# Two-layer trunk with attention, convolution and a 32-expert mixture of experts

A Trainium2 kernel in Tile, and a series of changes to it. Each change is traced through the code, then its result is given.

Each of two layers runs attention, a gated convolution and a routed mixture of 32 experts, with weights streamed from HBM by DMAs on the SP queue through `ring` and `k4` tiles. The experts go by in eight quads of two pairs. `quad` returns ten steps (`onehot`, `weights` and eight gathers) that build `xg` and `ws`, and `pair` computes gate, up and down products and returns row adders that scatter the result into `xT` (layer 0) or `xo` (layer 1). Row adders of one pair and gather steps of the next quad are issued inside the following `pair` call by `burst(0)` to `burst(3)`, while `man()` keeps TensorE, VectorE and ScalarE in code order. Waits between engines follow the recorded reads and writes of each tile, and a tile takes a slot of its tag at its first write.

## The inputs

The reference program's inputs, by name, type and shape:

~~~text
x: float32 [1, 256, 1024]
c: float32 [1, 1024]
ctx: float32 [1, 256, 1024]
c_ctx: float32 [1024]
norm1_g: float32 [2, 1024]
norm2_g: float32 [2, 1024]
w_mod: float32 [2, 1024, 6144]
b_mod: float32 [2, 6144]
w_in: float32 [2, 1024, 1792]
q_norm_g: float32 [2, 64]
k_norm_g: float32 [2, 64]
conv_w: float32 [2, 31, 1, 256]
conv_b: float32 [2, 256]
conv_ln_g: float32 [2, 256]
conv_ln_b: float32 [2, 256]
sink: float32 [2, 6]
w_out: float32 [2, 1024, 1024]
w_group: float32 [2, 1024, 4]
b_group: float32 [2, 4]
w_expert: float32 [2, 1024, 32]
b_expert: float32 [2, 32]
w_gate: float32 [2, 32, 1024, 512]
w_up: float32 [2, 32, 1024, 512]
w_down: float32 [2, 32, 512, 1024]
final_g: float32 [1024]
~~~

## The kernel

This version passes the check below. Parts that the changes do not touch are left out, as marked.

~~~python
from contextlib import ExitStack
import numpy as np
import concourse.bass as bass
import concourse.tile as tile
from concourse import mybir
from concourse.bass import ds
from concourse._compat import with_exitstack
F32 = mybir.dt.float32
F32R = mybir.dt.float32r
BF = mybir.dt.bfloat16
I32 = mybir.dt.int32
AF = mybir.ActivationFunctionType
OP = mybir.AluOpType
AX = mybir.AxisListType
ET = mybir.EngineType
PSUM = bass.MemoryType.PSUM
D = 1024
KC = D // 128
SEQ = 256
DEPTH = 2
HD = 64
NG, EPG, NE = 4, 8, 32
DE = 512
CONV_W = 31
PAD = CONV_W // 2
CAP = 64
EPS = 1e-6
SCALE = HD ** -0.5
NEG = -1.0e30
@with_exitstack
def trunk(ctx: ExitStack, tc: tile.TileContext, t_in, rope, out, cfg):
# ... lines 32 to 35 left out
    ring = ctx.enter_context(tc.tile_pool(name="ring", bufs=1))
    per = ctx.enter_context(tc.tile_pool(name="per", bufs=1))
    sm = ctx.enter_context(tc.tile_pool(name="sm", bufs=2))
    rt = ctx.enter_context(tc.tile_pool(name="rt", bufs=1))
    k4 = ctx.enter_context(tc.tile_pool(name="k4", bufs=cfg["k4"]))
    k2 = {t: ctx.enter_context(tc.tile_pool(name="k2" + t, bufs=n)) for t, n in cfg["k2"].items() if t != "a"}
    ps2 = ctx.enter_context(tc.tile_pool(name="ps2", bufs=2, space=PSUM))
    ps1 = ctx.enter_context(tc.tile_pool(name="ps1", bufs=4, space=PSUM))
    ctx.enter_context(tc.manual_schedule(engines={ET.SP}))
    def K4(name, shape=(128, 1024), dt=F32):
        return k4.tile(list(shape), dt, tag="k4", name=name)
    def K2(name, shape=(128, 512), dt=F32, tag="t"):
        t = k2[tag].tile([shape[0], 256 if tag == "m" else 512], dt, tag="k2" + tag, name=name)
        n = int(np.prod(shape[1:]))
        t = t[:, :n]
        if len(shape) == 3:
            t = t.rearrange("p (a b) -> p a b", a=shape[1])
        elif len(shape) == 4:
            t = t.rearrange("p (a b c) -> p a b c", a=shape[1], b=shape[2])
        return t
    def P2(name, dt=F32):
        return ps2.tile([128, 2, 512], dt, tag="p2", name=name)
    def P1(name, dt=F32):
        return ps1.tile([128, 512], dt, tag="p1", name=name)
    turn = [0]
    def slot(name):
        turn[0] += 1
        return ring.tile([128, 2048], F32, tag=f"ring{turn[0] % cfg['ring']}", name=name)
    def load_k(src, name):
        f = src.shape[1]
        t = slot(name)
        v = t[:, :src.shape[0] // 128 * f].rearrange("p (k f) -> p k f", f=f)
        sp.dma_start(v, src.rearrange("(k p) f -> p k f", p=128))
        return v
    def load_k4(src, name):
        v = K4(name, (128, src.shape[0] // 128, src.shape[1]))
        sp.dma_start(v, src.rearrange("(k p) f -> p k f", p=128))
        return v
    def load_rows(rows, name):
        t = slot(name)
        v = t[:, :rows.shape[1] * rows.shape[2]].rearrange("p (k f) -> p k f", f=rows.shape[2])
        sp.dma_start(v, rows)
        return v
    def load_rows_two(srcs, name):
        vs = [slot(name).rearrange("p (k f) -> p k f", f=512) for _ in srcs]
        for b in range(2):
            for v, src in zip(vs, srcs):
                sp.dma_start(v[:, 2 * b:2 * b + 2], src[:, 2 * b:2 * b + 2])
        return [lambda k, v=v: v[:, k] for v in vs]
    def load_two(srcs, name):
        vs = [slot(name).rearrange("p (k f) -> p k f", f=512) for _ in srcs]
        for b in range(2):
            for v, src in zip(vs, srcs):
                sp.dma_start(v[:, 2 * b:2 * b + 2], src[256 * b:256 * b + 256].rearrange("(k p) f -> p k f", p=128))
        return [lambda k, v=v: v[:, k] for v in vs]
# ... lines 91 to 99 left out
    ident = per.tile([128, 128], F32, name="ident")
    ve.tensor_scalar(ident, jp, 0.0, None, op0=OP.is_equal)
    identr = per.tile([128, 128], F32R, name="identr")
    ve.tensor_copy(identr, ident)
    identb = per.tile([128, 128], BF, name="identb")
    ve.tensor_copy(identb, ident)
    tri = per.tile([128, 128], BF, name="tri")
    ve.tensor_scalar(tri, jp, 0.0, None, op0=OP.is_gt)
    onesb = per.tile([128, 128], BF, name="onesb")
    ve.memset(onesb, 1.0)
    ones = per.tile([128, 1], F32, name="ones")
    ve.memset(ones, 1.0)
    onesc = per.tile([128, 128], F32, name="onesc")
    ve.memset(onesc, 1.0 / 256)
    masks = per.tile([128, 2, 128], BF, name="masks")
# ... lines 115 to 118 left out
    i64 = per.tile([128, 64], F32, name="i64")
    ve.tensor_copy(i64, i64i)
    sli = per.tile([128, 1], I32, name="sli")
    gp.iota(sli[0:64], pattern=[[0, 1]], base=1, channel_multiplier=1)
    gp.iota(sli[64:128], pattern=[[0, 1]], base=1, channel_multiplier=1)
    slotid = per.tile([128, 1], F32, name="slotid")
# ... lines 125 to 128 left out
    i32 = per.tile([128, 2, 32], F32, name="i32")
    ve.tensor_copy(i32, i32i)
    eid, gid = i32[:, 0], i32[:, 1]
    half = per.tile([128, 2], F32, name="half")
# ... lines 133 to 137 left out
    i16 = per.tile([128, 16], F32, name="i16")
    ve.tensor_copy(i16, i16i)
    thr = per.tile([32, 8], F32, name="thr")
    ve.tensor_scalar(thr, i64[:32, :8], float(CAP), None, op0=OP.mult)
    upto = per.tile([32, 32], F32, name="upto")
# ... lines 143 to 161 left out
    rope_t = per.tile([128, 2, 2, 64], F32, name="rope")
    gp.dma_start(rope_t, rope)
    def bcast_load(t, src, n):
        gp.dma_start(t, bass.AP(tensor=src.tensor, offset=src.offset, ap=[[0, 128], [1, n]]))
    gqk = per.tile([128, DEPTH, 2, 64], F32, name="gqk")
    rb = per.tile([128, DEPTH, 36], F32, name="rb")
    sinkb = per.tile([128, DEPTH, 6], F32, name="sinkb")
# ... lines 169 to 174 left out
    negsink = per.tile([128, DEPTH, 3, 2], F32, name="negsink")
    gp.tensor_scalar(negsink, sinkb.rearrange("p l (h j) -> p l j h", h=2), -1.0, None, op0=OP.mult)
    def sqrt_table(after):
        sc.activation(sm.tile([128, 1], F32, name="warm"), after[:, 0:1], AF.Sqrt, scale=0.0)
# ... lines 179 to 183 left out
    scT = per.tile([128, KC, 32], F32, name="scT")
# ... lines 185 to 188 left out
    va = per.tile([128, 128], F32, name="va")
    ve.tensor_copy(va, pv[:, 0:128])
    xT = per.tile([128, KC, 512], F32, name="xT")
    ssq0 = per.tile([128, 4], F32, name="ssq0")
# ... lines 193 to 204 left out
    vb = per.tile([128, 12], F32, name="vb")
    cw_ = per.tile([128, 124], F32, name="cw")
    cw = cw_.rearrange("p (l t h) -> p l t h", l=DEPTH, h=2)
    def conv_vectors():
        p = P1("pv23")
        pe.transpose(p[:, 0:12], vec3, ident[:12, :12])
        pe.transpose(p[:, 128:252], vec2, ident[:124, :124])
        sc.copy(vb, p[:, 0:12])
        sc.copy(cw_, p[:, 128:252])
    mod = [per.tile([128, 6, KC, 2], F32, name=f"mod{l}") for l in range(DEPTH)]
    amod = [per.tile([128, 2, KC, 2], F32, name=f"amod{l}") for l in range(DEPTH)]
    pick = ident.rearrange("p (q r) -> p q r", r=32)[:, :, 0:2]
    def mod_load(l, m, c0, nc, load=load_k):
# ... lines 218 to 222 left out
        def compute(two=False, eng=gp, between=None, p=None):
# ... lines 224 to 250 left out
            if m in (1, 4):
                g = va[:, 16 * (m == 4) + 8 * l + c0:16 * (m == 4) + 8 * l + c0 + nc]
                A = amod[l][:, m // 4, c0:c0 + nc]
# ... lines 254 to 256 left out
    todo = [(0, m) for m in range(2, 6)] + [(1, m) for m in range(6)]
    def fill(two=False):
        if todo:
            f = mod_load(*todo.pop(0), 0, 8)
            with tc.high_priority(offset=-cfg["fpri"]):
                f(two)
    def finish_mods(l, m):
        while todo and todo[0] <= (l, m):
            fill()
    def rstd(ssq, n, cnt, name):
        v = sm.tile([128, n], F32, name=name + "v")
        ve.tensor_scalar(v, ssq, 1.0 / cnt, EPS, op0=OP.mult, op1=OP.add)
        s = sm.tile([128, n], F32, name=name + "s")
        sc.activation(s, v, AF.Sqrt)
        r = sm.tile([128, n], F32, name=name + "r")
        ve.reciprocal(r, s)
        u = sm.tile([128, n], F32, name=name + "u")
# ... lines 274 to 277 left out
    def row_bcast(p, r, n):
        for i in range(n):
            pe.transpose(p[:, 128 * i:128 * i + 128], r[:, i:i + 1].to_broadcast([128, 128]), ident)
# ... lines 281 to 295 left out
        def scale(k):
            t = ts[k]
            for s in range(2):
                sl = slice(256 * s, 256 * s + 256)
                sc.activation(hs[k // 2][:, k % 2, sl], t[:, sl], AF.Identity, bias=mod[l][:, 0, k, s:s + 1])
# ... lines 301 to 308 left out
    def split_w(w, n, name, tag="w", eng=None):
        h = K2(name + "h", (128, n), F32R, tag)
        sc.copy(h, w)
        lo = K2(name + "l", (128, n), F32R, tag)
        (eng or cfg_eng("wl")).tensor_tensor(lo, w, h.bitcast(F32), op=OP.subtract)
        return h, lo
    class Splits:
        def __init__(self, w, n, chunks=range(KC), ahead=2, tag="w"):
            self.w, self.n, self.todo, self.made, self.tag = w, n, list(chunks), [], tag
            for _ in range(ahead):
                self.more()
        def more(self):
            if self.todo:
                self.made.append(split_w(self.w(self.todo.pop(0)), self.n, "w", self.tag))
        def next(self):
            self.more()
            return self.made.pop(0)
    def cfg_eng(key):
        pool = cfg.get(key, "v")
        count[key] = count.get(key, -1) + 1
        return {"v": ve, "g": gp}[pool[count[key] % len(pool)]]
    count = {}
    sums, ss1 = [], []
    def square(k, nt):
        q = K2("sq")
        sc.activation(q[:, :nt], xT[:, k, :nt], AF.Square)
        return q
    def sum_tokens(p, part, n_tile, first, last_):
        for i in range(n_tile):
            pe.matmul(p[:, i:i + 1], part[:, 128 * i:128 * i + 128], ones, start=first and i == 0, stop=last_ and i == n_tile - 1)
    def sum_squares(n_tile, name):
        p = P1(name)
        for j, a in enumerate(sums):
            sum_tokens(p, a, n_tile, j == 0, j == len(sums) - 1)
        sums.clear()
        return p[:, :n_tile]
# ... lines 345 to 355 left out
    def heads_of(ap):
        return ap.rearrange("p (h d) -> p h d", d=64)
    def head_rstd(views, nh, name):
        n = len(views)
        s = sm.tile([128, n, nh], F32, name=name + "s")
# ... lines 361 to 367 left out
    def layer(l):
        last = l == DEPTH - 1
        NT = 2 if last else 4
        N = 128 * NT
        NS = NT // 2
# ... lines 373 to 376 left out
        wr = rt.tile([128, KC, 64], F32, name="wr")
# ... lines 378 to 381 left out
        def passes(k, wh, wl):
            return ((wh, hH), (wh, hL), (wl, hH))
# ... lines 384 to 391 left out
        def load_u(j):
            wu.append(load_k4(w[256 * j:256 * j + 256, 640:1152], "wU"))
# ... lines 394 to 405 left out
        gpool = conv_pools.enter_context(tc.tile_pool(name=f"gpool{l}", bufs=1))
        k2["a"] = conv_pools.enter_context(tc.tile_pool(name=f"k2a{l}", bufs=cfg["k2"]["a"]))
        gpad = gpool.tile([128, 2, 2, SEQ + 2 * PAD], F32, name="gpad")
# ... lines 409 to 424 left out
        def product_u(pu, k, parts):
            for b in range(2):
                for n, (ww, hh) in enumerate(passes(k, *parts)):
                    pe.matmul(pu[:, b], ww[:, 128 * b:128 * b + 128], hh(k, 0, N), start=k == 0 and n == 0,
                              stop=k == KC - 1 and n == 2)
# ... lines 430 to 440 left out
        def mul_to(k):
            while muls and muls[0] <= k:
                h_mul(muls.pop(0))
        cf = cfg["fill"][l]
        cv = cfg["cv"][l]
        def product_kv(k, wh, wl, tiles=range(4)):
            for i in tiles:
                for n, (ww, hh) in enumerate(passes(k, wh, wl)):
                    pe.matmul(pk[i], hh(k, 128 * i, 128), ww, start=k == 0 and n == 0, stop=k == KC - 1 and n == 2)
            if l > 0 and k in cf[0]:
                fill(True)
# ... lines 452 to 457 left out
            def modulation(i, work=None):
                first[i](eng=ve, between=work, p=(pm[:, 0, 128 * (i % 4):128 * (i % 4) + 128], pm[:, 1, 16 * i:16 * i + 16]))
# ... lines 460 to 466 left out
            def splits(k):
                sk[k] = split_w(wKV(k), 512, "w", eng=ve)
                su[k] = split_u(k, 0)
# ... lines 470 to 499 left out
        V = K4("V", (128, 4, 256))
# ... lines 501 to 517 left out
        def conv(n):
            for m, t in taps[:n]:
                tap(m, t)
            del taps[:n]
# ... lines 522 to 574 left out
        def query_rstd():
            r = head_rstd(q0, 6, f"rq{NT}")
            for i in range(NT):
                ve.tensor_tensor(q0[i], q0[i], r[:, i, :, None].to_broadcast([128, 6, 64]), op=OP.mult)
                gp.tensor_tensor(q0[i], q0[i], gqk[:, l, 0, None, :].to_broadcast([128, 6, 64]), op=OP.mult)
# ... lines 580 to 660 left out
        def unit(g, j, i):
            nb = 1 if i < 2 else 2
            S = P2("S")
            for b in range(nb):
                for h in range(2):
# ... lines 666 to 668 left out
                    pe.matmul(o, q, kH[g][:, h, ks], start=True, stop=False)
                    pe.matmul(o, q, kL[g][:, h, ks], start=False, stop=not masked)
                    if masked:
                        pe.matmul(S[:, h, 128 - 128 * i:256 - 128 * i], identb, masks[:, i], start=False, stop=True)
            n = 2 * nb
            mx = sm.tile([128, 4], F32, name="mx")[:, :n]
            ve.tensor_reduce(mx, S.rearrange("p h (b k) -> p (h b) k", b=nb), axis=AX.X, op=OP.max)
            nm = sm.tile([128, 4], F32, name="nm")[:, :n]
# ... lines 677 to 682 left out
            P = K4("P", (128, 2, 512))
            lsum = sm.tile([128, 4], F32, name="lsum")[:, :n]
# ... lines 685 to 690 left out
            if g == 1:
                es = sm.tile([128, 4], F32, name="es")[:, :n]
# ... lines 693 to 696 left out
            rl = sm.tile([128, 4], F32, name="rl")[:, :n]
            ve.reciprocal(rl, lsum)
            PT = K4("PT", (128, 2, 512))
# ... lines 700 to 722 left out
            ve.tensor_tensor(qT[g](3 + j, 128 * i, nq), rs, mh.bitcast(F32), op=OP.subtract)
        conv(len(taps))
        n = 0
        for g in range(2):
            for j in range(3):
                for i in range(2 if last else 3):
                    unit(g, j, i)
                    if later:
                        later.pop(0)()
                    n += 1
                    if n in cf[4]:
                        fill()
        conv_norm()
        conv_pools.close()
        def mixed(c):
            if c in (3, 4):
                return cH[:, c - 3, :N], cL[:, c - 3, :N]
            g, j = c // 5, c % 5
            return qT[g](j, 0, N), qT[g](3 + j, 0, N)
        def chunked(a):
            return a.rearrange("t (a p k) -> t a k p", a=2, k=4)
        def bcast_row(m, s, name, of=lambda a: a):
            t = K4(name)
            p = P2(name)
            for k in range(KC):
                pe.transpose(p[:, k // 4, (k % 4) * 128:(k % 4) * 128 + 128],
                             mod[l][:, m, k, s:s + 1].to_broadcast([128, 128]), ident)
            t_ = t if of is not chunked else t.rearrange("t (a k p) -> t a k p", a=2, k=4)
            sc.copy(t_, of(p.rearrange("p a b -> p (a b)")))
            return t
        def router_bias():
# ... lines 754 to 756 left out
            c2 = sm.tile([2, 64], F32, name="c2")
            sc.copy(c2, p[0:2, :64])
            cb = rt.tile([128, 2, 36], F32, name="cb")
# ... lines 760 to 768 left out
        def load_wo(oh):
# ... lines 770 to 777 left out
            sp.dma_start(t[1][:, 0, :], src[512:640, cols])
            return lambda c: t[c // 4][:, c % 4, :]
        order = (0, 1, 2, 5, 6, 7, 3, 4)
        def product(po, o4, c, w):
            mh, ml = mixed(c)
            for n, (ww, mm) in enumerate(((w[0], mh), (w[0], ml), (w[1], mh))):
                pe.matmul(po, ww[:, 128 * o4:128 * o4 + 128], mm, start=c == order[0] and n == 0, stop=c == order[-1] and n == 2)
        NB = NT // 2
        nn = 128 * NB
        U = lambda k, c0, n: uT[k // 2][:, k % 2, c0:c0 + n]
        sq_ = {}
        def residual(o, po):
# ... lines 790 to 795 left out
            if o % 2 == 0:
                uT.append(K4("uT", (128, 2, 512)))
            for s in range(NS):
                sl = slice(256 * s, 256 * s + 256)
                sc.activation(uT[-1][:, o % 2, sl], xT[:, o, sl], AF.Identity, scale=amod[l][:, 1, o, s:s + 1])
        def logits(k):
            for hf in range(2):
                pe.matmul(pl[64 * hf:64 * hf + 64, :nn], wrA[hf % NS][:, k, :], xT[:, k, nn * hf:nn * hf + nn],
                          start=k == 0, stop=k == KC - 1)
        wo = [load_wo(0), load_wo(1)]
        pp2 = [P2("pwo"), P2("pwo")]
        pre = {}
        def gate_up(m, a, e, pr):
            return (wgate_d, wup_d)[m][l, 2 * pr + e][512 * a:512 * a + 512].rearrange("(p k) f -> p k f", k=4)
        def down(a, e, pr):
            return wdown_d[l, 2 * pr + e][256 * a:256 * a + 256].rearrange("(k p) d -> p k d", p=128)
        def down_half(h, e, pr):
            return wdown_d[l, 2 * pr + e][:, 512 * h:512 * h + 512].rearrange("(k p) d -> p k d", p=128)
        keys = [(p, m, a, e) for p in range(2) for m in range(3) for a in range(2) for e in range(2)]
        def weights_of(pr, m, a, e):
            return down(a, e, pr) if m == 2 else gate_up(m, a, e, pr)
        def preload():
            key = keys.pop(0)
            pre[key] = load_rows(weights_of(*key), "wp")
        def preload_k4():
            key = keys.pop(0)
            src = weights_of(*key)
            n = src.shape[1] // 2
            t = []
            for b in range(2):
                v = K4("wp", (128, n, src.shape[2]))
                sp.dma_start(v, src[:, n * b:n * b + n])
                t.append(v)
            pre[key] = t
        if cfg["xs"]:
            key = keys.pop(cfg["xk"])
            src = weights_of(*key)
            xs = extra.enter_context(tc.tile_pool(name=f"xs{l}", bufs=1)).tile([128, *src.shape[1:]], F32, name="xs")
            sp.dma_start(xs, src)
            pre[key] = xs
        late_mod = mod_load(*todo.pop(0), 0, 8) if todo else None
        for _ in range(cfg["ring"]):
            preload()
        def first_half(cs):
            for c in cs:
                w = split_w(wo[0](c), 512, "w")
                for o in range(4):
                    product(pp2[o // 2][:, o % 2, :N], o, c, w)
        first_half(order[:6])
        cb = router_bias()
        po_ = [P1("pwo") for _ in range(4)]
        for i in range(cfg["wo1"]):
            w = split_w(wo[1](order[i]), 512, "w")
            for o in range(4):
                product(po_[o][:, :N], o, order[i], w)
        first_half(order[6:])
        late = {}
        for c in order[cfg["wo1"]:]:
            t = K4("wo2", (128, 2, 512), F32R)
            sc.copy(t[:, 0], wo[1](c))
# ... lines 856 to 860 left out
        for s in range(NS):
            t = K2("wrA", (128, KC, 64))
            gp.tensor_tensor(t, wr, amod[l][:, 1, :, s, None].to_broadcast([128, KC, 64]), op=OP.mult)
            wrA.append(t)
        Brow = []
        for c in order[cfg["wo1"]:4]:
            for o in range(4):
                product(po_[o][:, :N], o, c, late[c])
        for i in range(4):
            residual(i, pp2[i // 2][:, i % 2])
        Brow.append(bcast_row(3, 0, "Brow", chunked))
        pl = P2("pl")[:, 0]
        for o in range(4):
# ... lines 874 to 876 left out
            for i in range(4):
                product(po_[o][:, :N], o, order[4 + i], late[order[4 + i]])
            if o == 0 and NS > 1:
                Brow.append(bcast_row(3, 1, "Brow", chunked))
            if o < 3:
                logits(o)
# ... lines 883 to 897 left out
        def tokens(t):
# ... lines 899 to 902 left out
            p = p.rearrange("p a b -> p (a b)")
            rows = lambda a: a.rearrange("t (a k p) -> t a k p", a=2, k=4)
            for a in range(2):
                ve.scalar_tensor_tensor(rows(h)[:, a], chunked(p)[:, a], r2[:, t:t + 1], rows(Brow[t // 2])[:, a],
                                        op0=OP.mult, op1=OP.add)
            sc.copy(hH[t], h)
            (ve if t in cfg["hv"] else gp).tensor_tensor(hL[t], h, hH[t].bitcast(F32), op=OP.subtract)
        for t in range(NT // 2):
            tokens(t)
# ... lines 912 to 916 left out
        lg = rt.tile([128, 4, 36], F32, name="lg")[:, :NT]
# ... lines 918 to 922 left out
        def T(name, n):
            i = used.setdefault(name, len(used))
            return tmp[i // 4][:, i % 4, :NT, :n]
        def T1(name):
            return rt.tile([128, 4], F32, name=name)[:, :NT]
        bc = lambda a, n: a[:, :, None].to_broadcast([128, NT, n])
        row = lambda a, n: a[:, None, :].to_broadcast([128, NT, n])
        glog, elog = lg[:, :, 0:4], lg[:, :, 4:36]
        gmx = T1("gmx")
        ve.tensor_reduce(gmx, glog, axis=AX.X, op=OP.max)
        xo = []
        def own_rows():
            for t in range(2):
                xo.append(K4("xo"))
                p = P2("xot")
                for k in range(KC):
# ... lines 939 to 962 left out
        if last:
            g2r = own_rows()
        for _ in range(cfg["pre"][l] - 2):
            preload_k4()
        if last:
            for i in range(cfg["prex"]):
                key = keys.pop(0)
                src = weights_of(*key)
                v = xT[:, 4 * i:4 * i + 4].rearrange("p k f -> p (k f)").rearrange("p (k f) -> p k f", f=src.shape[2])
# ... lines 972 to 982 left out
        selb = rt.tile([128, 4, 32], BF, name="selb")[:, :NT]
        ve.tensor_copy(selb, sel)
        def keep_warm(n):
            if n:
                p = P1("warm")
                for _ in range(n):
                    pe.matmul(p, identr, hH[0][:, 0:512], start=True, stop=True)
        keep_warm(cfg["kw"][l][0])
        pp = P1("pp")
        for t in range(NT):
# ... lines 993 to 996 left out
        pos = rt.tile([128, 4, 32], F32, name="pos")[:, :NT]
        ve.scalar_tensor_tensor(pos, pp[:, :32 * NT].rearrange("p (t e) -> p t e", e=32), 1.0, sel, op0=OP.add, op1=OP.mult)
        keep_warm(cfg["kw"][l][1])
        def expert_weights():
            ge = T("ge", 4)
            ve.tensor_tensor(ge, glog, bc(gmx, 4), op=OP.subtract)
            sc.activation(ge, ge, AF.Exp)
            e2 = T1("e2")
            ve.tensor_tensor(e2, m2, m1, op=OP.subtract)
            sc.activation(e2, e2, AF.Exp)
            gval = T1("gval")
            ve.tensor_reduce(gval, ge, axis=AX.X, op=OP.add)
            ve.reciprocal(gval, gval)
            w1 = T1("w1")
            ve.tensor_scalar(w1, e2, 1.0, None, op0=OP.add)
            ve.reciprocal(w1, w1)
            ve.tensor_tensor(w1, w1, gval, op=OP.mult)
            w2 = T1("w2")
            ve.tensor_tensor(w2, w1, e2, op=OP.mult)
            wt = rt.tile([128, 4, 32], F32, name="wt")[:, :NT]
            ve.tensor_tensor(wt, s1, bc(w1, 32), op=OP.mult)
            ve.tensor_tensor(s2, s2, bc(w2, 32), op=OP.mult)
            ve.tensor_tensor(wt, wt, s2, op=OP.add)
            whl = rt.tile([128, 4, 32, 2], F32R, name="whl")[:, :NT]
            ve.tensor_copy(whl[:, :, :, 0], wt)
            ve.tensor_tensor(whl[:, :, :, 1], wt, whl[:, :, :, 0].bitcast(F32), op=OP.subtract)
            cnt = rt.tile([32, 1], F32, name="cnt")
            ve.tensor_copy(cnt, pp[:32, 128:129])
            ppt = P1("ppt")
            for t in range(NT):
                pe.transpose(ppt[:32, 128 * t:128 * t + 128], pos[:, t, :], ident)
            posT = K2("posT", (32, 512), F32R)
            sc.copy(posT[:, :N], ppt[:32, :N])
            return wt, whl, cnt, posT
        def row_adders(YH, YL, oht, new=P1):
            def d_major(o):
                pc = new("pc")
                pe.matmul(pc, YH[:, 128 * o:128 * o + 128], oht, start=True, stop=False)
                pe.matmul(pc, YL[:, 128 * o:128 * o + 128], oht, start=False, stop=True)
                for s in range(2):
                    sl = slice(256 * s, 256 * s + 256)
                    ve.scalar_tensor_tensor(xT[:, o, sl], pc[:, sl], mod[l][:, 5, o, s:s + 1], xT[:, o, sl],
                                            op0=OP.mult, op1=OP.add)
            def t_major(t, hf):
                pc = new("pc")
                o_, sl = oht[:, 128 * t:128 * t + 128], slice(512 * hf, 512 * hf + 512)
                pe.matmul(pc, o_, YH[:, sl], start=True, stop=False)
                pe.matmul(pc, o_, YL[:, sl], start=False, stop=True)
                ve.tensor_tensor(xo[t][:, sl], xo[t][:, sl], pc, op=OP.add)
            if last:
                return [lambda t=t, hf=hf: t_major(t, hf) for hf in range(2) for t in range(2)]
            return [lambda o=o: d_major(o) for o in range(KC)]
        def y_tiles():
            return K4("YH", (128, 1024), F32R), K4("YL", (128, 1024), F32R), K4("Yg") if last else None
        def split_y(py, h, rows, tiles):
            YH, YL, y = tiles
            sl = slice(512 * h, 512 * h + 512)
            py = py[:rows]
            if last:
                ve.tensor_tensor(y[:rows, sl], py, g2r[:rows, sl], op=OP.mult)
                py = y[:rows, sl]
            sc.copy(YH[:rows, sl], py)
            ve.tensor_tensor(YL[:rows, sl], py, YH[:rows, sl].bitcast(F32), op=OP.subtract)
        def quad(qd):
            OH = K4("OH", (128, 4, 4, 64), F32R)
            xg = [K4("xg", (128, KC, 128)) for e in range(2)]
            ws = sm.tile([128, 2], F32, name="ws")
            cur = {}
            def onehot():
                n = NT // 2 if qd == 0 else NT
                for t in range(0, NT, n):
                    ve.tensor_tensor(OH[:, t:t + n], pos[:, t:t + n, 4 * qd:4 * qd + 4, None].to_broadcast([128, n, 4, 64]),
                                     i64[:, None, None, :].to_broadcast([128, n, 4, 64]), op=OP.is_equal)
            def gather(k):
                if k % 2 == 0:
                    cur["p"] = P1("pg")
                p = cur["p"]
                dst = p[:, 256 * (k % 2):256 * (k % 2) + 256]
                for t in range(NT):
                    rhs = OH[:, t].rearrange("p e s -> p (e s)")
                    pe.matmul(dst, hH[t][:, 128 * k:128 * k + 128], rhs, start=t == 0, stop=False)
                    pe.matmul(dst, hL[t][:, 128 * k:128 * k + 128], rhs, start=False, stop=t == NT - 1)
                if k % 2:
                    v = p.rearrange("p (b e s) -> p b e s", b=2, e=2)
                    for e in range(2):
                        sc.copy(xg[e][:, k - 1:k + 1, :], v[:, :, e])
            def weights():
                pw = P1("pw")
                for e in range(2):
                    for t in range(NT):
                        pe.matmul(pw[:, 4 * e:4 * e + 4], OH[:, t, 2 * e:2 * e + 2].rearrange("p e s -> p (e s)"),
                                  whl[:, t, 4 * qd + 2 * e:4 * qd + 2 * e + 2].rearrange("p e s -> p (e s)"),
                                  start=t == 0, stop=t == NT - 1)
                w8 = sm.tile([128, 2, 2, 2], F32, name="w8")
                for e in range(2):
                    ve.tensor_tensor(w8[:, e], pw[:, 4 * e:4 * e + 4].rearrange("p (a b) -> p a b", b=2),
                                     half[:, :, None].to_broadcast([128, 2, 2]), op=OP.mult)
                ve.tensor_reduce(ws, w8.rearrange("p e a b -> p e (a b)"), axis=AX.X, op=OP.add)
            return (xg, ws), [onehot, weights] + [lambda k=k: gather(k) for k in range(KC)]
        def weight(m, a, e, pr):
            t = pre.pop((pr, m, a, e), None) or load_rows(weights_of(pr, m, a, e), "we")
            if not isinstance(t, list):
                return lambda k: t[:, k]
            n = 1 if m == 2 else 2
            return lambda k: t[k // n][:, k % n]
        def pair(pr, xg, ws, burst, final, finish):
            p = P2("pgu")
            for m in range(2):
                for a in range(2):
                    w_ = (load_rows_two([weights_of(pr, m, a, e) for e in range(2)], "we") if final else
                          [weight(m, a, e, pr) for e in range(2)])
                    for k in range(4 * a, 4 * a + 4):
                        for e in range(2):
                            pe.matmul(p[64 * e:64 * e + 64, m, :], xg[:, k, 64 * e:64 * e + 64], w_[e](k % 4),
                                      start=k == 0, stop=k == KC - 1)
                if m == 0:
                    sil = K2("sil", tag="w")
                    sc.activation(sil, p[:, 0], AF.Silu)
                    if final:
                        sqrt_table(sil)
                    burst(0)
            act = K2("act", tag="w")
            ve.scalar_tensor_tensor(act, p[:, 1], ws, sil, op0=OP.mult, op1=OP.mult)
            burst(1)
            pt = P1("pat")
            for f in range(4):
                pe.transpose(pt[:, 128 * f:128 * f + 128], act[:, 128 * f:128 * f + 128], ident)
            actT = K2("actT", tag="w")
            sc.copy(actT, pt)
            burst(2)
            tiles = y_tiles()
            oht = K2("oht", (128, 512), F32R)
            def slots():
                pb = P1("pb")
                se = sm.tile([32, 2, 64], F32R, name="se")
                gp.tensor_copy(se, ident[:32, 2 * pr:2 * pr + 2, None].to_broadcast([32, 2, 64]))
                pe.matmul(pb[:, :N], se.rearrange("p a b -> p (a b)"), posT[:, :N], start=True, stop=True)
                ve.tensor_scalar(oht[:, :N], pb[:, :N], slotid, None, op0=OP.is_equal)
            def products(py, wd, fs):
                for f in fs:
                    for e in range(2):
                        pe.matmul(py[64 * e:64 * e + 64, :], actT[:, 128 * f + 64 * e:128 * f + 64 * e + 64],
                                  wd[e](f), start=f == 0, stop=f == 3)
            slots()
            if final:
                for h in range(2):
                    py = P2("py")[:, 0]
                    wd = load_rows_two([down_half(h, e, pr) for e in range(2)], "we")
                    products(py, wd, range(2))
                    if h == 0:
                        burst(3)
                    else:
                        finish(0, tiles, oht[:, :N], py)
                    products(py, wd, range(2, 4))
                    if h == 0 or not last:
                        split_y(py, h, 128, tiles)
                finish(1, tiles, oht[:, :N], py)
                return []
            py = P2("py")
            for a in range(2):
                wd = [weight(2, a, e, pr) for e in range(2)]
                for f in range(2 * a, 2 * a + 2):
                    for h in range(2):
                        for e in range(2):
                            pe.matmul(py[64 * e:64 * e + 64, h], actT[:, 128 * f + 64 * e:128 * f + 64 * e + 64],
                                      wd[e](f % 2)[:, 512 * h:512 * h + 512], start=f == 0, stop=f == 3)
                if a == 0:
                    burst(3)
            for h in range(2):
                split_y(py[:, h], h, 128, tiles)
            return row_adders(tiles[0], tiles[1], oht[:, :N])
        def overflow():
            nbl = rt.tile([32, 1], F32, name="nbl")
            full = rt.tile([32, 8], F32, name="full")
            ve.tensor_tensor(full, cnt.to_broadcast([32, 8]), thr, op=OP.is_gt)
            ve.tensor_reduce(nbl, full, axis=AX.X, op=OP.add)
            pe_ = P1("pends")
            pe.matmul(pe_[:, :32], nbl.to_broadcast([32, 128]), upto, start=True, stop=True)
            ends = rt.tile([128, 32], F32, name="ends")
            ve.tensor_copy(ends, pe_[:, :32])
            before = K2("before").rearrange("p (b e) -> p b e", e=32)
            eb = ends[:, None, :].to_broadcast([128, 16, 32])
            ve.tensor_tensor(before, eb, i16[:, :, None].to_broadcast([128, 16, 32]), op=OP.is_le)
            tab = rt.tile([128, 17], F32, name="tab")
            ve.tensor_reduce(tab[:, :16], before, axis=AX.X, op=OP.add)
            ve.tensor_copy(tab[:, 16:17], ends[:, 31:32])
            ve.tensor_tensor(before, before, eb, op=OP.mult)
            off = rt.tile([128, 16], F32, name="off")
            ve.tensor_reduce(off, before, axis=AX.X, op=OP.max)
            ve.tensor_tensor(off, i16, off, op=OP.subtract)
            ve.tensor_scalar(off, off, 1.0, float(CAP), op0=OP.add, op1=OP.mult)
            tabi = rt.tile([128, 17], I32, name="tabi")
            ve.tensor_scalar(tabi, tab, 31.0, None, op0=OP.min)
            return tabi, off
# ... lines 1191 to 1203 left out
        def block(i, e, off, sb):
            pc = rt.tile([128, 4], F32, name="bpos")[:, :NT]
            ve.tensor_copy(pc[:, :, None], pos[:, :, ds(e, 1)])
            oc = rt.tile([128, 1], F32, name="boff")
            ve.tensor_copy(oc, off[:, ds(i, 1)])
            ve.tensor_scalar(pc, pc, oc, None, op0=OP.subtract)
            wc = rt.tile([128, 4], F32, name="bw")[:, :NT]
# ... lines 1211 to 1216 left out
            for k in range(KC):
                for t in range(NT):
                    dst = p[:, 64 * k:64 * k + 64]
                    pe.matmul(dst, hH[t][:, 128 * k:128 * k + 128], OHx[:, t], start=t == 0, stop=False)
                    pe.matmul(dst, hL[t][:, 128 * k:128 * k + 128], OHx[:, t], start=False, stop=t == NT - 1)
            xg = sb["bx"]
            ve.tensor_copy(xg.rearrange("p k s -> p (k s)"), p)
            p = sb["p"][1]
            for t in range(NT):
                pe.transpose(p[:64, 128 * t:128 * t + 128], OHf[:, t], ident)
            oht = sb["boht"]
            sc.copy(oht[:, :N], p[:64, :N])
            p = sb["p"][0]
            for t in range(NT):
                pe.matmul(p[:64, 0:1], OHf[:, t], wc[:, t:t + 1], start=t == 0, stop=t == NT - 1)
            ws = rt.tile([64, 1], F32, name="bws")
            ve.tensor_copy(ws, p[:64, 0:1])
            p = sb["p2"]
            for m, src in enumerate((wgate_d, wup_d)):
                for k2_ in range(4):
# ... lines 1237 to 1239 left out
                    for b in range(2):
                        k = 2 * k2_ + b
                        pe.matmul(p[:64, m, :], xg[:, k, :], w_[:, b, :], start=k == 0, stop=k == KC - 1)
            sil, act, actT = sb["bsil"], sb["bact"], sb["bactT"]
            sc.activation(sil[:64], p[:64, 0], AF.Silu)
            ve.scalar_tensor_tensor(act[:64], p[:64, 1], ws, sil[:64], op0=OP.mult, op1=OP.mult)
            pt = sb["p"][1]
            for f in range(4):
# ... lines 1248 to 1251 left out
                gp.dma_start(w_, wdown_d[l, ds(e, 1), 128 * f:128 * f + 128, :].rearrange("o p (h d) -> p (o h) d", h=2))
                for h in range(2):
                    pe.matmul(p[:64, h, :], actT[:, 64 * f:64 * f + 64], w_[:, h, :], start=f == 0, stop=f == 3)
            for h in range(2):
                split_y(p[:, h], h, 64, sb["y"])
            YH, YL = sb["y"][:2]
            turn = [0]
            def new(name):
                turn[0] ^= 1
                return sb["p"][turn[0]]
            for f in row_adders(YH[:64], YL[:64], oht[:, :N], new):
                f()
        (cur, steps), table = quad(0), []
        onehot, weights = steps[:2]
        gathers = steps[2:]
        for f in [onehot] + gathers:
            f()
        wt, whl, cnt, posT = expert_weights()
        rorder.close()
        def finish(h, tiles, oht, py):
            YH, YL, Yg = tiles
            if not last:
                adders = row_adders(YH, YL, oht)
                for o in range(4 * h, 4 * h + 4):
                    adders[o]()
                    q = sq_[o] = square(o, N)
                    if o in (1, 2, 3):
                        gp.tensor_tensor(sq_[0], sq_[0], q, op=OP.add)
                if h == 1:
                    p = P1("ss1")
                    for i, o in enumerate((0, 4, 5, 6, 7)):
                        sum_tokens(p, sq_[o], NT, i == 0, i == 4)
                    ss1.append(p[:, :NT])
                return
            if h == 0:
                adders = row_adders(YH, YL, oht)
                for t in range(2):
                    adders[t]()
                    sc.activation(scr[t][:, 0:512], xo[t][:, 0:512], AF.Square, accum_out=ssf[:, t, 0:1])
                    gp.tensor_tensor(xo[t][:, 0:512], xo[t][:, 0:512], fg[:, 0:512], op=OP.mult)
                return
            for q in range(2):
                sl = slice(512 + 256 * q, 768 + 256 * q)
                ve.tensor_tensor(Yg[:, sl], py[:, 256 * q:256 * q + 256], g2r[:, sl], op=OP.mult)
            for q in range(2):
                sl = slice(512 + 256 * q, 768 + 256 * q)
                for t in range(2):
                    pc = P1("pc")
                    pe.matmul(pc[:, :256], oht[:, 128 * t:128 * t + 128].bitcast(F32), Yg[:, sl], start=True, stop=True)
                    ve.tensor_tensor(xo[t][:, sl], xo[t][:, sl], pc[:, :256], op=OP.add)
                    sc.activation(scr[t][:, sl], xo[t][:, sl], AF.Square, accum_out=ssf[:, t, q + 1:q + 2])
            ss = sm.tile([128, 2], F32, name="ssfin")
            ve.tensor_reduce(ss, ssf, axis=AX.X, op=OP.add)
            r = rstd(ss, 2, D, "fin")
            for t in range(2):
                sl = slice(512, 1024)
                ve.scalar_tensor_tensor(scr[t][:, sl], xo[t][:, sl], r[:, t:t + 1], fg[:, sl], op0=OP.mult, op1=OP.mult)
                sc.activation(scr[t][:, 0:512], xo[t][:, 0:512], AF.Identity, scale=r[:, t:t + 1])
                for sl in (slice(0, 512), slice(512, 1024)):
                    sp.dma_start(out[0, 128 * t:128 * t + 128, sl], scr[t][:, sl])
        man = lambda: tc.manual_schedule(engines={ET.PE, ET.DVE, ET.Activation})
        adders = []
        for qd in range(8):
            nxt, steps = quad(qd + 1) if qd < 7 and (qd or cfg["n0"]) else (None, [])
            for e in range(2):
                if qd == 0 and e == 1 and not cfg["n0"]:
                    nxt, steps = quad(1)
                if not last and qd == 7 and e == 1:
                    trans.enter_context(tc.manual_schedule(engines={ET.PE, ET.DVE, ET.Activation, ET.Pool}))
                with man():
                    n = 6 if qd else 0
                    mine, steps = (steps[:n], steps[n:]) if e == 0 else (steps, [])
                    at = [adders[:3] if qd or e else [weights], mine[:6], adders[3:5], adders[5:]]
                    at[3] += mine[6:]
                    if qd == 0 and e == 1:
                        at[2].append(lambda: table.append(overflow()))
                    def burst(i):
                        for f in at[i]:
                            f()
                    final = qd == 7 and e == 1
                    if final and last:
                        fg = K4("fg")
                        bcast_load(fg, fg_d, D)
                        scr = [K4("fs") for _ in range(2)]
                        ssf = sm.tile([128, 2, 3], F32, name="ssf")
                    adders = pair(2 * qd + e, cur[0][e], cur[1][:, e:e + 1], burst, final, finish)
            cur = nxt
            if qd == 1:
                extra.close()
            if qd == 5:
                for f in adders:
                    f()
                adders = []
                overflow_blocks(*table[0])
    for l in range(DEPTH):
        layer(l)
_INS = ["x", "c", "ctx", "c_ctx", "norm1_g", "norm2_g", "w_mod", "b_mod", "w_in", "q_norm_g", "k_norm_g", "conv_w",
        "conv_b", "conv_ln_g", "conv_ln_b", "sink", "w_out", "w_group", "b_group", "w_expert", "b_expert", "w_gate",
        "w_up", "w_down", "final_g"]
_CFG = {"g0": 6, "hv": (3,), "fpri": 1000, "kw": ((12, 6), (6, 4)), "prex": 2, "ff": (3, 2), "n0": 0, "wo1": 2,
# ... lines 1352 to 1354 left out
        "st": (((0, 0, 0, 0, 1, 0, 0, 0), (1, 0, 1, 0, 1, 0, 1, 0), (0, 2, 0, 1, 1, 1, 1, 0)), ((0, 1, 0, 1, 0, 0, 1, 0), (0, 1, 2, 0, 1, 1, 1, 0), (0, 0, 0, 0, 0, 0, 0, 0))),
        "fill": (((), (7,), (2,), (2, 6), (2,)), ((), (0,), (2, 7), (2,), ())), "wl": "vvvvvg"}
def _rope_table():
    n_freq = HD // 4
# ... lines 1359 to 1364 left out
def build(shapes, cfg=None):
    import concourse.bacc as bacc
    nc = bacc.Bacc("TRN2", target_bir_lowering=False, num_devices=1)
    t_in = [nc.dram_tensor(f"in_{n}_dram", shapes[n], F32, kind="ExternalInput").ap() for n in _INS]
    rope = nc.dram_tensor("in_rope_dram", (128, 2, 2, 64), F32, kind="ExternalInput").ap()
    out = nc.dram_tensor("out_0_dram", (1, SEQ, D), F32, kind="ExternalOutput").ap()
    with tile.TileContext(nc, schedule_with_timeline_sim=bool((cfg or _CFG).get("tls"))) as tc:
        trunk(tc, t_in, rope, out, cfg or _CFG)
    return nc
def kernel(**inputs):
# ... lines 1375 to 1381 left out
~~~

## The check

Each version is built for the chip and then run in the instruction-level simulator with its race detector on. The run must end, and the outputs must be finite and agree with the reference within bounds. A version can fail by a data race (a PSUM bank conflict among them), a semaphore race, a deadlock, NaN or inf, wrong values, a read of memory that it has not written, or a refusal by the build. The simulator fills memory that was never written with NaN and refuses most reads of bytes that still belong to an earlier tile. Tile gives a tile its slot at its first write; tiles of one tag take their slots in the order in which the code first writes them, while other ready work may be reordered; a deadlock over slots is found when the kernel is built.

## Change 1, to the kernel above

~~~diff
--- before.py
+++ after.py
@@ -1137,8 +1137,8 @@
                     for e in range(2):
                         pe.matmul(py[64 * e:64 * e + 64, :], actT[:, 128 * f + 64 * e:128 * f + 64 * e + 64],
                                   wd[e](f), start=f == 0, stop=f == 3)
-            slots()
             if final:
+                slots()
                 for h in range(2):
                     py = P2("py")[:, 0]
                     wd = load_rows_two([down_half(h, e, pr) for e in range(2)], "we")
@@ -1164,7 +1164,7 @@
                     burst(3)
             for h in range(2):
                 split_y(py[:, h], h, 128, tiles)
-            return row_adders(tiles[0], tiles[1], oht[:, :N])
+            return [slots] + row_adders(tiles[0], tiles[1], oht[:, :N])
         def overflow():
             nbl = rt.tile([32, 1], F32, name="nbl")
             full = rt.tile([32, 8], F32, name="full")
@@ -1264,10 +1264,12 @@
         (cur, steps), table = quad(0), []
         onehot, weights = steps[:2]
         gathers = steps[2:]
-        for f in [onehot] + gathers:
+        ng = cfg["g0"]
+        for f in [onehot] + gathers[:ng]:
             f()
         wt, whl, cnt, posT = expert_weights()
         rorder.close()
+        rest = gathers[ng:] + [weights]
         def finish(h, tiles, oht, py):
             YH, YL, Yg = tiles
             if not last:
@@ -1321,7 +1323,9 @@
                 with man():
                     n = 6 if qd else 0
                     mine, steps = (steps[:n], steps[n:]) if e == 0 else (steps, [])
-                    at = [adders[:3] if qd or e else [weights], mine[:6], adders[3:5], adders[5:]]
+                    if qd == 0 and e == 0:
+                        mine = rest
+                    at = [adders[:4], mine[:6], adders[4:6], adders[6:]]
                     at[3] += mine[6:]
                     if qd == 0 and e == 1:
                         at[2].append(lambda: table.append(overflow()))
~~~

The change defers `slots` into the list that `pair` returns, shifts the burst slices, and moves the last two gathers of the first quad, with `weights`, into the first pair's `burst(1)`. Two things are to be checked: whether all of `xg` and `ws` is written before the first pair reads it, and whether `oht` is written before any row adder reads it.

`cfg["g0"]` is 6, so only `gather(0)` to `gather(5)` run before the loop, and their `sc.copy(xg[e][:, k - 1:k + 1, :], v[:, :, e])` fills chunks 0 to 5. `rest` holds `gather(6)`, `gather(7)` and `weights`. In the first pair `at[0]` is empty and `at[1]` is `rest`, so all three are issued at `burst(1)`, after the whole `for m in range(2)` loop.

That loop reads `xg[:, k, 64 * e:64 * e + 64]` for all eight chunks. At `m == 0`, `k == 6` the code has not yet written the chunk, so no wait guards the matmul, and the `k4` slot still carries an earlier tile's bytes there. `ws` has the same fault, because `act` reads it one line above `burst(1)`. The matmul is met first, since `act` needs the finished products. A chip would multiply stale data.

`[slots] + row_adders(...)` has nine entries in layer 0 and five in layer 1. The slices `[:4]`, `[4:6]`, `[6:]` keep `slots` first, so `oht` precedes its readers. The unwritten chunks of `xg` decide.

Verdict: it reads memory that it has not written, or goes out of bounds.

Result: the version read memory that it had not written, or went out of bounds.

~~~text
RuntimeError: Attempt to read data for sbuf tensor xg_3392 (id: 518) accessed memory that's potentially conflicting with
  - Brow_3085 (line 46, id: 475)
~~~

## Change 2, to the kernel above

~~~diff
--- before.py
+++ after.py
@@ -1137,8 +1137,8 @@
                     for e in range(2):
                         pe.matmul(py[64 * e:64 * e + 64, :], actT[:, 128 * f + 64 * e:128 * f + 64 * e + 64],
                                   wd[e](f), start=f == 0, stop=f == 3)
-            slots()
             if final:
+                slots()
                 for h in range(2):
                     py = P2("py")[:, 0]
                     wd = load_rows_two([down_half(h, e, pr) for e in range(2)], "we")
@@ -1164,7 +1164,7 @@
                     burst(3)
             for h in range(2):
                 split_y(py[:, h], h, 128, tiles)
-            return row_adders(tiles[0], tiles[1], oht[:, :N])
+            return [slots] + row_adders(tiles[0], tiles[1], oht[:, :N])
         def overflow():
             nbl = rt.tile([32, 1], F32, name="nbl")
             full = rt.tile([32, 8], F32, name="full")
@@ -1321,7 +1321,7 @@
                 with man():
                     n = 6 if qd else 0
                     mine, steps = (steps[:n], steps[n:]) if e == 0 else (steps, [])
-                    at = [adders[:3] if qd or e else [weights], mine[:6], adders[3:5], adders[5:]]
+                    at = [adders[:4] if qd or e else [weights], mine[:6], adders[4:6], adders[6:]]
                     at[3] += mine[6:]
                     if qd == 0 and e == 1:
                         at[2].append(lambda: table.append(overflow()))
~~~

The change makes every non-final pair return `slots` at the head of its row adders, so that the next pair's `burst(0)` (or, after `qd == 5`, the drain) runs it, and moves the burst boundaries up by one. Two things are to be checked: whether each `oht` is written before its row adders read it and in an order its slots allow, and whether every returned step runs exactly once.

`ve.tensor_scalar(oht[:, :N], pb[:, :N], slotid, ...)` inside `slots` is the only writer of `oht`, and `slots` is entry 0 of the returned list. `burst(0)` of the next pair runs `adders[:4]`, so `slots` is issued before the first adder's matmul, which then waits on that write. `oht` and `pr` belong to one call of `pair`. Pair n's `oht` is last read in `burst(3)` of pair n+1 in layer 0 and in `burst(2)` in layer 1, and the next one is written in `burst(0)` of pair n+2, so one is live at a time. Two overlap only in the final pair of layer 0, where `slots()` is called directly before `burst(3)`; the kernel it starts from already holds two there, so slot demand does not grow.

Layer 0 has 1 + 8 entries, cut 4, 2 and 3; layer 1 has 1 + 4, cut 4, 1 and 0. After `qd == 5` the loop `for f in adders` runs the whole list, `slots` first. At `qd == 6` the test `qd or e` gives an empty slice, so the first quad's `weights` runs only in pair 0. In the final pair `burst(3)` stands at `h == 0`, ahead of `finish` at `h == 1`.

Verdict: it passes the check.

Result: the version passed the check.

## Change 3, to the kernel above

~~~diff
--- before.py
+++ after.py
@@ -1143,9 +1143,7 @@
                     py = P2("py")[:, 0]
                     wd = load_rows_two([down_half(h, e, pr) for e in range(2)], "we")
                     products(py, wd, range(2))
-                    if h == 0:
-                        burst(3)
-                    else:
+                    if h == 1:
                         finish(0, tiles, oht[:, :N], py)
                     products(py, wd, range(2, 4))
                     if h == 0 or not last:
@@ -1164,7 +1162,7 @@
                     burst(3)
             for h in range(2):
                 split_y(py[:, h], h, 128, tiles)
-            return row_adders(tiles[0], tiles[1], oht[:, :N])
+            return [slots] + row_adders(tiles[0], tiles[1], oht[:, :N])
         def overflow():
             nbl = rt.tile([32, 1], F32, name="nbl")
             full = rt.tile([32, 8], F32, name="full")
@@ -1321,7 +1319,7 @@
                 with man():
                     n = 6 if qd else 0
                     mine, steps = (steps[:n], steps[n:]) if e == 0 else (steps, [])
-                    at = [adders[:3] if qd or e else [weights], mine[:6], adders[3:5], adders[5:]]
+                    at = [adders[:4] or [weights], mine[:6], adders[4:6], adders[6:]]
                     at[3] += mine[6:]
                     if qd == 0 and e == 1:
                         at[2].append(lambda: table.append(overflow()))
~~~

The change keeps the direct `slots()` call, also returns `slots` with the row adders, drops `burst(3)` from the final pair, and selects `[weights]` whenever `adders` is empty. Two things are to be checked: whether all of the preceding pair's row adders run in the final pair, and whether `weights` runs only while the first quad's `OH` and `ws` are live.

Pair 14 returns nine entries in layer 0: `slots` and `d_major` 0 to 7. The final pair calls `burst(0)`, `burst(1)` and `burst(2)`, which run `adders[:4]`, the empty `mine[:6]` and `adders[4:6]`. `adders[6:]` sits in `at[3]`, and no `burst(3)` is left on that path, so `d_major` 5, 6 and 7 are dropped and `xT` loses part of pair 14. This is a fault of values, which a run would show; the fault below stops the build first.

After `qd == 5` the line `adders = []` empties the list, so at `qd == 6`, `e == 0` the expression `adders[:4] or [weights]` selects `weights` a second time. It writes the first quad's `ws`, which must hold its slot until then.

`sm` gives each tag two slots. Quad 0's `ws` holds one to `qd == 6`; quad 1's holds one until `act` at `qd == 1`, `e == 1`. Quad 2's `weights`, in `burst(1)` at `qd == 1`, `e == 0`, needs a third. Its VectorE reduce waits, and under `man()` both releasing VectorE instructions stand behind it. No slot can come free.

Verdict: it deadlocks.

Result: the version deadlocked.

~~~text
DeadlockException: Deadlock detected!
Tile ws_3855 (needed by I-3944, InstTensorReduce from kernel.py::1094) is waiting for a slot of tag 'ws' (without tag= or offset=, a tile's tag is its name) of pool 'sm' (bufs=2); all of that tag's slots are held by ws_3394, ws_3598.
Tile se_4271 (needed by I-4272, InstTensorCopy from kernel.py::1132) is waiting for a slot of tag 'se' (without tag= or offset=, a tile's tag is its name) of pool 'sm' (bufs=2); all of that tag's slots are held by se_4083, se_4187.
Tile pc_4026 (needed by I-4027, InstMatmult from kernel.py::1034) is waiting for a slot of tag 'p1' of pool 'ps1' (bufs=4); all of that tag's slots are held by pb_4003, pc_3990, pc_3995, pc_4021.
[cut]
~~~

## Change 4, on top of change 2

~~~diff
--- before.py
+++ after.py
@@ -1099,7 +1099,7 @@
                 return lambda k: t[:, k]
             n = 1 if m == 2 else 2
             return lambda k: t[k // n][:, k % n]
-        def pair(pr, xg, ws, burst, final, finish):
+        def pair(pr, xg, ws, fill, final, finish):
             p = P2("pgu")
             for m in range(2):
                 for a in range(2):
@@ -1109,21 +1109,24 @@
                         for e in range(2):
                             pe.matmul(p[64 * e:64 * e + 64, m, :], xg[:, k, 64 * e:64 * e + 64], w_[e](k % 4),
                                       start=k == 0, stop=k == KC - 1)
-                if m == 0:
-                    sil = K2("sil", tag="w")
-                    sc.activation(sil, p[:, 0], AF.Silu)
-                    if final:
-                        sqrt_table(sil)
-                    burst(0)
+                        if k % 2:
+                            if not final or m == 0:
+                                fill()
+            sil = K2("sil", tag="w")
+            sc.activation(sil, p[:, 0], AF.Silu)
+            if final:
+                sqrt_table(sil)
             act = K2("act", tag="w")
             ve.scalar_tensor_tensor(act, p[:, 1], ws, sil, op0=OP.mult, op1=OP.mult)
-            burst(1)
+            for _ in range(cfg["ff"][0] if final else 2):
+                fill()
             pt = P1("pat")
             for f in range(4):
                 pe.transpose(pt[:, 128 * f:128 * f + 128], act[:, 128 * f:128 * f + 128], ident)
             actT = K2("actT", tag="w")
             sc.copy(actT, pt)
-            burst(2)
+            for _ in range(cfg["ff"][1] if final else 1):
+                fill()
             tiles = y_tiles()
             oht = K2("oht", (128, 512), F32R)
             def slots():
@@ -1137,15 +1140,15 @@
                     for e in range(2):
                         pe.matmul(py[64 * e:64 * e + 64, :], actT[:, 128 * f + 64 * e:128 * f + 64 * e + 64],
                                   wd[e](f), start=f == 0, stop=f == 3)
+                    if f % 2:
+                        fill()
             if final:
                 slots()
                 for h in range(2):
                     py = P2("py")[:, 0]
                     wd = load_rows_two([down_half(h, e, pr) for e in range(2)], "we")
                     products(py, wd, range(2))
-                    if h == 0:
-                        burst(3)
-                    else:
+                    if h == 1:
                         finish(0, tiles, oht[:, :N], py)
                     products(py, wd, range(2, 4))
                     if h == 0 or not last:
@@ -1160,8 +1163,7 @@
                         for e in range(2):
                             pe.matmul(py[64 * e:64 * e + 64, h], actT[:, 128 * f + 64 * e:128 * f + 64 * e + 64],
                                       wd[e](f % 2)[:, 512 * h:512 * h + 512], start=f == 0, stop=f == 3)
-                if a == 0:
-                    burst(3)
+                    fill()
             for h in range(2):
                 split_y(py[:, h], h, 128, tiles)
             return [slots] + row_adders(tiles[0], tiles[1], oht[:, :N])
@@ -1261,13 +1263,15 @@
                 return sb["p"][turn[0]]
             for f in row_adders(YH[:64], YL[:64], oht[:, :N], new):
                 f()
-        (cur, steps), table = quad(0), []
+        (cur, steps), queue, table = quad(0), [], []
         onehot, weights = steps[:2]
         gathers = steps[2:]
-        for f in [onehot] + gathers:
+        ng = cfg["g0"]
+        for f in [onehot] + gathers[:ng]:
             f()
         wt, whl, cnt, posT = expert_weights()
         rorder.close()
+        queue += [lambda a=a: [f() for f in gathers[a:a + 2]] for a in range(ng, KC, 2)] + [weights]
         def finish(h, tiles, oht, py):
             YH, YL, Yg = tiles
             if not last:
@@ -1309,6 +1313,9 @@
                 sc.activation(scr[t][:, 0:512], xo[t][:, 0:512], AF.Identity, scale=r[:, t:t + 1])
                 for sl in (slice(0, 512), slice(512, 1024)):
                     sp.dma_start(out[0, 128 * t:128 * t + 128, sl], scr[t][:, sl])
+        def step():
+            if queue:
+                queue.pop(0)()
         man = lambda: tc.manual_schedule(engines={ET.PE, ET.DVE, ET.Activation})
         adders = []
         for qd in range(8):
@@ -1319,22 +1326,20 @@
                 if not last and qd == 7 and e == 1:
                     trans.enter_context(tc.manual_schedule(engines={ET.PE, ET.DVE, ET.Activation, ET.Pool}))
                 with man():
-                    n = 6 if qd else 0
+                    n = len(steps) // 2 if qd else cfg["n0"]
                     mine, steps = (steps[:n], steps[n:]) if e == 0 else (steps, [])
-                    at = [adders[:4] if qd or e else [weights], mine[:6], adders[4:6], adders[6:]]
-                    at[3] += mine[6:]
                     if qd == 0 and e == 1:
-                        at[2].append(lambda: table.append(overflow()))
-                    def burst(i):
-                        for f in at[i]:
-                            f()
+                        mine = mine + [lambda: table.append(overflow())]
+                    queue += adders[:5] + mine[:2] + adders[5:7] + mine[2:4] + adders[7:] + mine[4:]
                     final = qd == 7 and e == 1
                     if final and last:
                         fg = K4("fg")
                         bcast_load(fg, fg_d, D)
                         scr = [K4("fs") for _ in range(2)]
                         ssf = sm.tile([128, 2, 3], F32, name="ssf")
-                    adders = pair(2 * qd + e, cur[0][e], cur[1][:, e:e + 1], burst, final, finish)
+                    adders = pair(2 * qd + e, cur[0][e], cur[1][:, e:e + 1], step, final, finish)
+                    while queue:
+                        step()
             cur = nxt
             if qd == 1:
                 extra.close()
~~~

The change replaces the four bursts with a `queue` that `pair` steps through between its matmuls, and queues the first quad's last two gathers and `weights`. Two things are to be checked: whether those steps write `xg` and `ws` before the first pair reads them, and whether the previous pair's row adders leave the queue before `finish` squares `xT` in the final pair.

`queue` starts with two entries: one lambda for `gather(6)` and `gather(7)`, since `range(6, 8, 2)` has one value, and `weights`. With `cfg["n0"]` at 0 the first pair adds nothing. At `m == 0` the `fill()` after `k == 1` runs both gathers and the one after `k == 3` runs `weights`. The matmul at `k == 6` and the later `act` thus follow the writes of `xg` and `ws`, and each waits on them. These fills interrupt an open accumulation in `pgu`, but they write `ps1` tiles, which have banks of their own. The Trainium skill's page "PSUM — Partial Sum Buffer" says that a group's first matmul clears `has_written` bits, not data, and only in the bank it writes.

A non-final pair has 8 + 2 + 1 + 4 = 15 fills, and `while queue` empties any rest before the next pair. From `qd == 1` to `qd == 6` `n` is 5, so `gather(2)` fills half of a `pg` tile in one pair and `gather(3)` the other half in the next; that tile holds one of the four `ps1` slots meanwhile, and the other three turn over. The final pair finds nine entries in layer 0 (`slots` and eight adders) or five in layer 1. It fills 4 times at `m == 0`, then `cfg["ff"]` adds 3 and 2, which makes 9. All adders are issued before the `h` loop, hence before `finish` reads `xT`.

Verdict: it passes the check.

Result: the version passed the check.

## Change 5, on top of change 4

~~~diff
--- before.py
+++ after.py
@@ -1140,10 +1140,8 @@
                     for e in range(2):
                         pe.matmul(py[64 * e:64 * e + 64, :], actT[:, 128 * f + 64 * e:128 * f + 64 * e + 64],
                                   wd[e](f), start=f == 0, stop=f == 3)
-                    if f % 2:
-                        fill()
+            slots()
             if final:
-                slots()
                 for h in range(2):
                     py = P2("py")[:, 0]
                     wd = load_rows_two([down_half(h, e, pr) for e in range(2)], "we")
~~~

The change calls `slots()` directly in every pair while non-final pairs still return it, and removes the `fill()` calls from `products`. Two things are to be checked: whether writing `oht` twice leaves correct values and enough slots for its row adders, and whether the final pair's remaining `fill()` calls finish the queued row adders before `finish` squares `xT`.

`oht = K2("oht", (128, 512), F32R)` is made once per `pair` call, so the direct `slots()` and the queued one write the same tile, and the second takes no new slot. Both compute from the same `posT` and `pr`, so the values agree, and both writes are VectorE work in code order. The queued `slots` heads `adders[:5]`, so every adder follows the second write. When a non-final pair n calls `slots()`, 11 fills have run; in layer 0, where the queue holds 13 entries or more, entries 12 and 13, `adders[7:]`, still read pair n-1's `oht`. Two `oht` tiles overlap there, and the kernel at the top also overlaps two, with three adders left for `burst(3)`. Each call's `se` is read by the very next matmul, so its two slots turn over.

The final pair fills after `k` = 1, 3, 5 and 7 at `m == 0`, then 3 and 2 times from `cfg["ff"]`: nine fills. Its queue holds nine entries in layer 0 and five in layer 1. The queue is empty before `slots()`, so the removed fills in `products` had nothing to run there, and every `d_major` write to `xT` precedes `square` in `finish`.

Verdict: it passes the check.

Result: the version passed the check.

## Change 6, on top of change 2

~~~diff
--- before.py
+++ after.py
@@ -1321,7 +1321,7 @@
                 with man():
                     n = 6 if qd else 0
                     mine, steps = (steps[:n], steps[n:]) if e == 0 else (steps, [])
-                    at = [adders[:4] if qd or e else [weights], mine[:6], adders[4:6], adders[6:]]
+                    at = [adders[:3] if qd or e else [weights], mine[:6], adders[3:5], adders[5:]]
                     at[3] += mine[6:]
                     if qd == 0 and e == 1:
                         at[2].append(lambda: table.append(overflow()))
~~~

The change moves the burst boundaries back to three and five, while the list they slice still begins with `slots`. Two things are to be checked: whether the three slices run `slots` and every row adder once, with `oht` written before it is read, and whether the adders left for `burst(3)` update `xT` before `finish` squares it.

The list has nine entries in layer 0. `adders[:3]` is `slots` and `d_major` 0 and 1, `adders[3:5]` is 2 and 3, and `adders[5:]` is 4 to 7: 3 + 2 + 4 = 9. In layer 1 five entries split 3, 2 and 0. `slots` is issued first in `burst(0)`, or first in the `for f in adders` drain after `qd == 5`, so every adder's matmul waits on the write of its own call's `oht`. `burst(3)` now asks for four `pc` tiles from the four slots of `ps1`. Each `pc` is read by VectorE in the order in which TensorE writes it, so a waiting `pc` depends only on earlier work.

In the final pair `burst(3)` stands at `h == 0`, after that pair's own `slots()` has filled a different `oht`. It issues `d_major` 4 to 7 of pair 14. `finish(0, ...)` comes at `h == 1` and squares chunks 0 to 3, which bursts 0 and 2 have updated; `finish(1, ...)` squares 4 to 7. Each `square` reads `xT[:, k, :nt]` after those VectorE writes in the code, so it waits on them.

Verdict: it passes the check.

Result: the version passed the check.
